# A change to a kernel

A Trainium2 kernel in Tile. Each change is traced through the code before it is run; then its result is given, and at the end why.

## The inputs

From the reference program:

~~~python
D_MODEL = 1024
BATCH = 1
SEQ = 256
DEPTH = 2
MLA_HEADS = 4
QK_NOPE_DIM = 128
QK_ROPE_DIM = 64
QK_HEAD_DIM = QK_NOPE_DIM + QK_ROPE_DIM
V_HEAD_DIM = 128
Q_LORA_RANK = 256
KV_LORA_RANK = 128
ROPE_THETA = 10000.0
SB_HEADS = 4
SB_HEAD_DIM = 128
D_FF = 2816
CONV_WIDTH = 3
BLOCK_Q = 128
SUB = 16
N_SUB = BLOCK_Q // SUB
EPS = 1e-6
N_MOD = 6
MLA_WIDTH = MLA_HEADS * V_HEAD_DIM
SB_WIDTH = SB_HEADS * SB_HEAD_DIM
IN_SPLITS = (Q_LORA_RANK, KV_LORA_RANK, QK_ROPE_DIM, SB_WIDTH, SB_WIDTH, SB_WIDTH, D_MODEL, D_MODEL)
D_IN = sum(IN_SPLITS)
IN_SPLIT_POINTS = [sum(IN_SPLITS[:i + 1]) for i in range(len(IN_SPLITS) - 1)]
GRID_W = 64
CTX_LEN = 256
HEAD_DIM = 64
N_HEADS_A = 8
N_KV_A = 2
N_HEADS_B = 8
N_KV_B = 2
BRANCH_WIDTH = 512
CONV_K = 3
WINDOW = 128
Q_BLOCK = 128
N_BRANCH = 3
N_EXPERTS = 16
EXPERT_HIDDEN = 1024
CAPACITY_FACTOR = 2
ROPE_BASE = 10000.0
NEG_INF = -1e30
KV_A = N_KV_A * HEAD_DIM
KV_B = N_KV_B * HEAD_DIM
KV_END = 2 * KV_A + 2 * KV_B
def setup_inputs(seed=0):
    out = dict(first_inputs(seed))
    for name, value in second_inputs(seed + 1).items():
        if name != "x":
            out[name + "_2"] = value
    return out
def setup_inputs(seed=0):
    import zlib
    import numpy as np
    out = dict(_drawn_inputs(seed))
    spreads = {}
    factors = {'g_norm1': 7.918,
     'b_in': 6.365,
     'g_q_lat': 8.0,
     'g_kv_lat': 8.0,
     'g_q_head': 8.0,
     'g_k_head': 8.0,
     'g_norm2': 5.15,
     'b_conv': 5.183,
     'ctx_2': 2.939,
     'g_mix_2': 5.053,
     'g_ffn_2': 17.013,
     'qg_a_2': 38.721,
     'kg_a_2': 37.868,
     'qg_b_2': 50.464,
     'kg_b_2': 58.255,
     'sink_b_2': 8.0}
    for name, (base, spread) in spreads.items():
        noise = np.random.default_rng([zlib.crc32(name.encode()), seed]).standard_normal(out[name].shape)
        drawn = base * np.exp(spread * noise) if base else spread * noise
        out[name] = __import__('jax').numpy.asarray(drawn.astype(out[name].dtype))
    for name, factor in factors.items():
        out[name] = (out[name] * factor).astype(out[name].dtype)
    return out
~~~

## The kernel

This version passes the check below. Parts that the changes do not touch are left out, as marked.

~~~python
import math
from contextlib import ExitStack
import numpy as np
import concourse.bass as bass
import concourse.tile as tile
from concourse import mybir
F32 = mybir.dt.float32
F32R = mybir.dt.float32r
I32 = mybir.dt.int32
AF = mybir.ActivationFunctionType
OP = mybir.AluOpType
AX = mybir.AxisListType
PSUM = bass.MemoryType.PSUM
P = 128
S = 256
D = 1024
KT = D // P
DEPTH = 2
DFF = 2816
EPS = 1e-6
NEG = -1e30
N_EXP = 16
CAP = 32
GE = 4
NW = 5
N8 = 6
CONST_WIDTHS = [
# ... lines 28 to 33 left out
CONST_AT = {}
# ... lines 35 to 38 left out
NCONST = _at
def shape_constants():
# ... lines 41 to 76 left out
    c["halfpi"][:] = math.pi / 2
    c["one"][:] = 1.0
    return np.ascontiguousarray(np.concatenate([c[n] for n, _ in CONST_WIDTHS + CONST_WIDTHS2], axis=1).astype(np.float32))
class Kernel:
    def __init__(self, tc, ctx, io, out, consts):
        self.tc, self.nc, self.io, self.out = tc, tc.nc, io, out
        self.n = 0
        self.one = ctx.enter_context(tc.tile_pool(name="one", bufs=1))
        self.sb = ctx.enter_context(tc.tile_pool(name="sb", bufs=1))
        self.ps = ctx.enter_context(tc.tile_pool(name="ps", bufs=1, space=PSUM))
        self.cst = self.one.tile([P, NCONST], F32, name="cst")
        self.nc.sync.dma_start(self.cst, consts[:, :NCONST])
        self.consts = consts
        self.rt = self.one.tile([P, 2, S], F32, name="rope")
        self.fill = []
        self.wsel = 0
    def c(self, name):
        a, w = CONST_AT[name]
        return self.cst[:, a:a + w]
    def t(self, shape, tag, bufs, dt=F32):
        self.n += 1
        return self.sb.tile(list(shape), dt, name=f"{tag}_{self.n}", tag=tag, bufs=bufs)
    def k8(self, shape, dt=F32):
        return self.t(shape, "k8", N8, dt)
    def k4(self, shape, dt=F32):
        return self.t(shape, "k4", 5, dt)
    def k2(self, shape, dt=F32):
        return self.t(shape, "k2", 5, dt)
    def k1(self, shape, dt=F32):
        return self.t(shape, "k1", 9, dt)
    def tiny(self, shape, dt=F32):
        return self.t(shape, "tiny", 24, dt)
    def wh(self, shape, dt=F32R):
        return self.t(shape, "wh", 2, dt)
    def wl(self, shape, dt=F32R):
        return self.t(shape, "wl", 2, dt)
    def mm(self, shape=(P, 512)):
        self.n += 1
        return self.ps.tile(list(shape), F32, name=f"mm_{self.n}", tag="mm", bufs=2)
    def dd(self, shape=(P, S)):
        self.n += 1
        return self.ps.tile(list(shape), F32, name=f"dd_{self.n}", tag="dd", bufs=2)
    def acc(self, shape=(P, 512)):
        self.n += 1
        return self.ps.tile(list(shape), F32, name=f"acc_{self.n}", tag="acc", bufs=3)
    def filler(self, n):
        for _ in range(n):
            if not self.fill:
                return
            self.fill.pop(0)()
    def drain(self):
        self.filler(len(self.fill))
    def wload(self, src, k0, nk, c0, nc_, tag="w"):
        t = self.t([P, nk, nc_], tag, {"w": NW, "k8": N8, "pt": 2}.get(tag, 1))
        self.nc.sync.dma_start(t, src[k0 * P:(k0 + nk) * P, c0:c0 + nc_].rearrange("(k p) n -> p k n", p=P))
        return t
    def wload_pairs(self, src, k0, nk, c0, nc_):
        t = self.t([P, nk, nc_], "w", NW)
        for f in range(2):
            r = f * 256 + k0 * 64
            self.nc.sync.dma_start(t[f * 64:(f + 1) * 64],
                                   src[r:r + nk * 64, c0:c0 + nc_].rearrange("(k p) n -> p k n", p=64))
        return t
    def split(self, src, h, l):
        self.nc.scalar.copy(h, src)
        self.nc.vector.tensor_tensor(l, src, h.bitcast(F32), op=OP.subtract)
    def wsplit(self, shape, parts):
        h, l = self.wh(shape), self.wl(shape)
        for src, put in parts:
            self.split(src, put(h), put(l))
        return h, l
    def wsplit1(self, src, shape):
        return self.wsplit(shape, [(src, lambda t: t)])
    def mm3(self, ps, w, x, first=True, last=True, group=False):
        ops = []
        for k in range(len(w)):
            (wh, wl), (xh, xl) = w[k], x[k]
            ops += [(wh, xh), (wh, xl), (wl, xh)]
        for i, (a, b) in enumerate(ops):
            self.nc.tensor.matmul(ps, a, b, start=first and i == 0, stop=last and i == len(ops) - 1,
                                  skip_group_check=group)
    def fm(self, ps, w, x, **kw):
        wh, wl = w
        xh, xl = x
        kn = wh.shape[1]
        self.mm3(ps, [(wh[:, k], wl[:, k]) for k in range(kn)], [(xh[:, k], xl[:, k]) for k in range(kn)], **kw)
    def table(self, name):
        self.pre = self.nc.scalar.preload_act_table_set(name)
    def rsqrt(self, ps, n, scale, shape=None):
        nc = self.nc
        big = n > 256
        mk = self.k2 if big else self.k1
        y = mk([P, n])
        v = mk([P, n])
        u = mk([P, n])
        if shape is None:
            f = lambda a: a
        else:
            f = lambda a: a.rearrange("p (a b) -> p a b", a=shape[0])
        nc.scalar.activation(f(y), ps, AF.Ln, bias=self.c("eps"), scale=scale)
        nc.vector.tensor_scalar(f(v), ps, scale, EPS, op0=OP.mult, op1=OP.add)
        nc.scalar.activation(y, y, AF.Exp, scale=-0.5)
        nc.vector.tensor_tensor(u, y, y, op=OP.mult)
        nc.vector.scalar_tensor_tensor(u, u, -0.5, v, op0=OP.mult, op1=OP.mult)
        nc.vector.scalar_tensor_tensor(y, u, 1.5, y, op0=OP.add, op1=OP.mult)
        return y
    def to_fm(self, src_dram, dst):
        nc = self.nc
        tm = self.k8([P, 2, D])
        nc.sync.dma_start(tm, src_dram.rearrange("(t p) d -> p t d", p=P))
        for t in range(2):
            for g in range(2):
                ps = self.mm((P, 4, P))
                for i in range(4):
                    k = 4 * g + i
                    nc.tensor.transpose(ps[:, i], tm[:, t, k * P:(k + 1) * P], self.c("ident"))
                nc.vector.tensor_copy(dst[:, 4 * g:4 * g + 4, t * P:(t + 1) * P], ps)
    def rows_to_cols(self, n, pieces, name):
        nc = self.nc
        r = self.t([P, P], "rows", 2)
        for row, col, src, rows, cols in pieces:
            nc.sync.dma_start(r[row:row + rows, col:col + cols], src.rearrange("(r c) -> r c", c=cols))
        ps = self.mm((P, P))
        nc.tensor.transpose(ps[:, :n], r[:n], self.c("ident")[:n, :n])
        o = self.t([P, n], name, 2)
        nc.vector.tensor_copy(o, ps[:, :n])
        return o
    def setup(self):
        nc, io = self.nc, self.io
        r = self.t([P, P], "rows", 2)
        for i, n in enumerate(("c", "c_2", "c_ctx_2")):
            src = io[n] if n == "c_ctx_2" else io[n][0]
            nc.sync.dma_start(r[8 * i:8 * i + 8], src.rearrange("(r c) -> r c", c=P))
        nc.scalar.activation(r[:24], r[:24], AF.Silu)
        ps = self.mm((P, P))
        nc.tensor.transpose(ps[:, :24], r[:24], self.c("ident")[:24, :24])
        cc = self.one.tile([P, 24], F32, name="ccol")
        nc.vector.tensor_copy(cc, ps[:, :24])
        self.cs1 = self.one.tile([P, KT, 32], F32, name="cs1")
        self.cs2 = self.one.tile([P, KT, 32], F32, name="cs2")
# ... lines 217 to 220 left out
        self.x = self.one.tile([P, KT, S], F32, name="x_res")
    def rope_tables(self):
        nc, io = self.nc, self.io
        cos, sin = self.rt[:, 0], self.rt[:, 1]
        pi = self.k1([P, S], I32)
        nc.sync.dma_start(pi, io["positions"].to_broadcast([P, S]))
# ... lines 227 to 233 left out
        c2 = 2031.0 / 2.0 ** 20
        c3 = 2 * math.pi - c1 - c2
        for v in (c1, c2, c3):
            nc.vector.scalar_tensor_tensor(a, b, -v, a, op0=OP.mult, op1=OP.add)
        lim = 3.1415925
        nc.vector.tensor_scalar(a, a, lim, -lim, op0=OP.min, op1=OP.max)
        nc.scalar.activation(sin, a, AF.Sin)
        nc.vector.scalar_tensor_tensor(b, a, -1.0, a, op0=OP.mult, op1=OP.max)
        nc.scalar.activation(cos, b, AF.Sin, bias=self.c("halfpi"), scale=-1.0)
    def ada(self, name, w, cs, bias, ns):
        mod = self.t([P, ns, 48], name, 2)
        state = {}
        def chunk(b, k):
            def go():
                nc = self.nc
                t = self.t([P, 2048], "w", NW)
                nc.sync.dma_start(t, w[k * P:(k + 1) * P, b * 2048:(b + 1) * 2048])
                if k == 0:
                    self.n += 1
                    state[b] = self.ps.tile([P, 512], F32, name=f"ad_{self.n}", tag="ad", bufs=1)
                for g in range(4):
                    nc.tensor.matmul(state[b][32 * g:32 * g + 32], cs[:, k], t[:, g * 512:(g + 1) * 512],
                                     start=k == 0, stop=k == KT - 1)
                if k == KT - 1:
                    r = self.k2([P, 512])
                    nc.vector.tensor_copy(r, state[b])
                    ps = self.mm((P, 4, 4, 2))
                    for j in range(4):
                        nc.tensor.matmul(ps[:, j], r[:, j * P:(j + 1) * P], self.c("sel"), start=True, stop=True)
                    for s in range(ns):
                        o = mod[:, s, 16 * b:16 * b + 16].rearrange("p (g j) -> p j g", j=4)
                        i = bias[:, 16 * b:16 * b + 16].rearrange("p (g j) -> p j g", j=4)
                        nc.vector.tensor_tensor(o, ps[:, :, :, s], i, op=OP.add)
            return go
        return mod, [chunk(b, k) for b in range(3) for k in range(KT)]
    def norm(self, x, a, b):
        nc = self.nc
        ps = self.mm((P, S))
        for k in range(KT):
            sq = self.k1([P, S])
            nc.scalar.activation(sq, x[:, k], AF.Square)
            nc.tensor.matmul(ps, self.c("ones"), sq, start=k == 0, stop=k == KT - 1)
        r = self.rsqrt(ps, S, 1.0 / D)
        for k in range(KT):
            h = self.k1([P, S])
            nc.vector.tensor_tensor(h, x[:, k], r, op=OP.mult)
            yield k, h, a[:, k:k + 1], b[:, k:k + 1]
    def norm_hl(self, x, a, b):
        nc = self.nc
        hh = self.t([P, KT, S], "hh", 1, F32R)
        hl = self.t([P, KT, S], "hl", 1, F32R)
        for k, h, ak, bk in self.norm(x, a, b):
            nc.vector.tensor_scalar(h, h, ak, bk, op0=OP.mult, op1=OP.add)
            self.split(h, hh[:, k], hl[:, k])
        return hh, hl
    def scale_cols(self, g, sc):
        a = self.tiny([P, KT])
        self.nc.vector.scalar_tensor_tensor(a, sc, 1.0, g, op0=OP.add, op1=OP.mult)
        return a
    def half(self, src, n):
        a = self.tiny([P, n])
        self.nc.vector.tensor_scalar(a, src, 0.5, None, op0=OP.mult)
        return a
# ... lines 297 to 311 left out
        c3 = self.rows_to_cols(88, [(0, 0, wc[4 * DFF:6 * DFF], 44, P), (44, 0, v("b_conv"), 44, P)], "c3")
        return c1, c2, c3
    def first_layer(self, l, cols, mod, then):
        nc, io = self.nc, self.io
        c1, c2, c3 = cols
# ... lines 317 to 319 left out
        hh, hl = h = self.norm_hl(x, self.scale_cols(c1[:, 48:56], m[:, 8:16]), m[:, 0:8])
        bias = lambda i: c1[:, 64 + i:65 + i]
        gates_b = self.half(c1[:, 80:96], 16)
        def proj(w, j):
            ps = self.dd()
            self.fm(ps, self.wsplit1(w[:, :, j * P:(j + 1) * P], [P, KT, P]), h)
            return ps
        w = self.wload(w_in, 0, KT, 0, 256)
        ql = self.k2([P, 2, S])
        pq = self.mm((P, S))
        for j in range(2):
            ps = proj(w, j)
            nc.scalar.activation(ql[:, j], ps, AF.Identity, bias=bias(j))
            sq = self.k1([P, S])
            nc.scalar.activation(sq, ps, AF.Square, bias=bias(j))
            nc.tensor.matmul(pq, self.c("ones"), sq, start=j == 0, stop=j == 1)
        rq = self.rsqrt(pq, S, 1.0 / 256)
        qnh, qnl = self.k2([P, 2, S], F32R), self.k2([P, 2, S], F32R)
        for j in range(2):
            q = self.k1([P, S])
            nc.vector.scalar_tensor_tensor(q, ql[:, j], c1[:, 96 + j:97 + j], rq, op0=OP.mult, op1=OP.mult)
            self.split(q, qnh[:, j], qnl[:, j])
        w = self.wload(w_in, 0, KT, 256, 192)
        ps = proj(w, 0)
        kl, sq = self.k1([P, S]), self.k1([P, S])
        nc.scalar.activation(kl, ps, AF.Identity, bias=bias(2))
        nc.scalar.activation(sq, ps, AF.Square, bias=bias(2))
        pk = self.mm((P, S))
        nc.tensor.matmul(pk, self.c("ones"), sq, start=True, stop=True)
        rk = self.rsqrt(pk, S, 1.0 / 128)
        knh, knl = self.k1([P, 1, S], F32R), self.k1([P, 1, S], F32R)
        q = self.k1([P, S])
        nc.vector.scalar_tensor_tensor(q, kl, c1[:, 98:99], rk, op0=OP.mult, op1=OP.mult)
        self.split(q, knh[:, 0], knl[:, 0])
        wk = self.wsplit([P, KT, P], [(w[:, :, P:P + 64], lambda t, a=a: t[:, :, a:a + 64]) for a in (0, 64)])
        ps = self.dd()
        self.fm(ps, wk, h)
        kr, krsq = self.k1([P, S]), self.k1([P, S])
        nc.scalar.activation(kr, ps, AF.Identity, bias=bias(3))
        nc.scalar.activation(krsq, ps, AF.Square, bias=bias(3))
        nc.vector.tensor_scalar(kr, kr, c1[:, 102:103], None, op0=OP.mult)
        kr = self.rope(kr, None, self.rt[:, 0], self.rt[:, 1])
        wq = self.wload(io["w_uq"][l], 0, 2, 0, 768)
        wqv = wq.rearrange("p k (h e) -> p k h e", h=4)
        qk = self.k8([P, 2, 4, S])
        qn, kn = qk[:, 0], qk[:, 1]
# ... lines 366 to 370 left out
                                       for k in range(2)])
        sqr = []
        for p in range(2):
            ps = self.dd()
            self.fm(ps, [a[:, :, p * P:(p + 1) * P] for a in wr], (qnh, qnl))
            sq = self.k1([P, S])
            nc.scalar.activation(sq, ps, AF.Square)
            nc.vector.tensor_scalar(qr[:, p], ps, c1[:, 100:101], None, op0=OP.mult)
            sqr.append(sq)
        for hd in range(4):
            ps = self.dd()
            self.fm(ps, [a[:, :, hd * P:(hd + 1) * P] for a in wn], (qnh, qnl))
            sq = self.k1([P, S])
            nc.scalar.activation(sq, ps, AF.Square)
            nc.vector.tensor_scalar(qn[:, hd], ps, c1[:, 99:100], None, op0=OP.mult)
            o = psq[hd // 2][:, hd % 2]
            nc.tensor.matmul(o, self.c("ones"), sq, start=True, stop=False)
            nc.tensor.matmul(o, self.c("ones_bot" if hd % 2 else "ones_top"), sqr[hd // 2], start=False, stop=True)
        qr = self.rope(qr, 2, self.rt[:, 0], self.rt[:, 1])
        for p in range(2):
# ... lines 391 to 402 left out
        nc.gpsimd.memset(krp, 0.0)
        psk = [self.acc((P, 2, S)) for _ in range(2)]
        for hd in range(4):
            ps = self.dd()
            self.fm(ps, [a[:, :, hd * P:(hd + 1) * P] for a in wn], (knh, knl))
            sq = self.k1([P, S])
            nc.scalar.activation(sq, ps, AF.Square)
            nc.vector.tensor_scalar(kn[:, hd], ps, c1[:, 101:102], None, op0=OP.mult)
            o = psk[hd // 2][:, hd % 2]
            nc.tensor.matmul(o, self.c("ones"), sq, start=True, stop=False)
            nc.tensor.matmul(o, self.c("ones_top"), krsq, start=False, stop=True)
        for t in range(2):
            ps = self.mm()
            self.mm3(ps, [(knh[:, 0, t * P:(t + 1) * P], knl[:, 0, t * P:(t + 1) * P])], [(wv[0][:, 0], wv[1][:, 0])])
            nc.scalar.copy(v_mla[:, t], ps)
        for p in range(2):
            r = self.rsqrt(psk[p], 512, 1.0 / 192, (2, S)).rearrange("p (a b) -> p a b", a=2)
            nc.vector.tensor_tensor(kn[:, 2 * p:2 * p + 2], kn[:, 2 * p:2 * p + 2], r, op=OP.mult)
            for f in range(2):
                a = slice(64 * f, 64 * f + 64)
                nc.vector.tensor_tensor(krp[a, 2 * p + f], kr[a], r[a, f], op=OP.mult)
        qks = self.k8([P, 2, 4, S])
        qs, ks = qks[:, 0], qks[:, 1]
        for dst, b0, c0 in ((qs, 4, 448), (ks, 8, 960)):
            for cc in range(2):
                w = self.wload(w_in, 0, KT, c0 + 256 * cc, 256)
                for j in range(2):
                    ps = proj(w, j)
                    i = 2 * cc + j
                    nc.scalar.activation(dst[:, i], ps, AF.Identity, bias=bias(b0 + i))
        ym = self.k8([P, 2, 4, S], F32R)
        self.mla_attention(qn, qr, kn, krp, v_mla, ym)
        bv = self.k2([P, 512])
        nc.sync.dma_start(bv, io["b_in"][l:l + 1, 1472:1984].to_broadcast([P, 512]))
        vs = self.k4([P, 2, 512])
        for cc in range(2):
# ... lines 439 to 445 left out
        self.sb_attention(qs, ks, vs, ysb)
        gt = [self.t([P, 8, S], "pt", 2) for _ in range(2)]
        for g in range(8):
            w = self.wload(w_in, 0, KT, 1984 + 256 * g, 256)
            for j in range(2):
                i = 2 * g + j
                ps = proj(w, j)
                nc.scalar.activation(gt[i // 8][:, i % 8], ps, AF.Tanh, bias=gates_b[:, i:i + 1], scale=0.5)
            self.filler(2)
        mh = self.t([P, KT, S], "hh", 1, F32R)
        ml = self.t([P, KT, S], "hl", 1, F32R)
        for g in range(2):
            wb = [self.wload(io[n][l], 0, 4, 512 * g, 512) for n in ("w_branch_mla", "w_branch_sb")]
            for j in range(4):
                i = 4 * g + j
                tt = []
                for b, y in ((0, ym), (1, ysb)):
# ... lines 463 to 465 left out
                    u = self.k1([P, S])
                    nc.vector.scalar_tensor_tensor(u, gt[b][:, i], 1.0, ps, op0=OP.add, op1=OP.mult)
                    tt.append(u)
                nc.vector.tensor_tensor(tt[0], tt[0], tt[1], op=OP.add)
# ... lines 470 to 477 left out
    def tokens(self, ps, w, hh, hl):
        for f in range(2):
            ws = self.wsplit1(w[:, 4 * f:4 * f + 4], [P, 4, w.shape[2]])
            for t in range(2):
                a = slice(t * P, (t + 1) * P)
                self.mm3(ps[t], [(hh[:, 4 * f + k, a], hl[:, 4 * f + k, a]) for k in range(4)],
                         [(ws[0][:, k], ws[1][:, k]) for k in range(4)], first=f == 0, last=f == 1)
    def out_proj(self, w_out, merged, gate, x):
        for g in range(4):
            w = self.wload(w_out, 0, KT, 256 * g, 256)
            for j in range(2):
                i = 2 * g + j
                ps = self.dd()
                self.fm(ps, self.wsplit1(w[:, :, j * P:(j + 1) * P], [P, KT, P]), merged)
                self.nc.vector.scalar_tensor_tensor(x[:, i], ps, gate[:, i:i + 1], x[:, i], op0=OP.mult, op1=OP.add)
    def rope(self, q, n, cos, sin):
        nc = self.nc
        if n is None:
            ps = self.mm((P, S))
            o, u = self.k1([P, S]), self.k1([P, S])
            nc.tensor.matmul(ps, self.c("rot"), q, start=True, stop=True)
        else:
            ps = self.mm((P, n, S))
            o, u = self.k2([P, n, S]), self.k2([P, n, S])
            nc.tensor.matmul(ps, self.c("rot"), q, start=True, stop=True)
            cos, sin = (a[:, None, :].to_broadcast([P, n, S]) for a in (cos, sin))
        nc.vector.tensor_tensor(o, q, cos, op=OP.mult)
        nc.vector.tensor_tensor(u, ps, sin, op=OP.mult)
        nc.vector.tensor_tensor(o, o, u, op=OP.add)
        return o
    def mla_attention(self, qn, qr, kn, krp, v, y):
        nc = self.nc
        sc = 192.0 ** -0.5
        for hd in range(4):
            ps = self.acc()
            for i, (o, n) in enumerate(((0, P), (P, S))):
                a = slice(i * P, (i + 1) * P)
                dst = ps[:, o:o + n]
                nc.tensor.matmul(dst, qn[:, hd, a], kn[:, hd, 0:n], start=True, stop=False, skip_group_check=True)
                nc.tensor.matmul(dst, qr[:, hd // 2, a], krp[:, hd, 0:n], start=False, stop=False,
                                 skip_group_check=True)
                nc.tensor.matmul(ps[:, o + n - P:o + n], self.c("ident"), self.c("mask_m"), start=False, stop=True,
                                 skip_group_check=True)
            mx, sm = self.tiny([P, 2]), self.tiny([P, 2])
            e = self.k2([P, 384])
            for i, (o, n) in enumerate(((0, P), (P, S))):
                nc.vector.reduce_max(mx[:, i:i + 1], ps[:, o:o + n], axis=AX.X)
            nc.vector.tensor_scalar(mx, mx, -sc, None, op0=OP.mult)
            for i, (o, n) in enumerate(((0, P), (P, S))):
                nc.scalar.activation(e[:, o:o + n], ps[:, o:o + n], AF.Exp, bias=mx[:, i:i + 1], scale=sc,
                                     accum_out=sm[:, i:i + 1])
            nc.vector.reciprocal(sm, sm)
            for i, (o, n) in enumerate(((0, P), (P, S))):
                nc.vector.tensor_scalar(e[:, o:o + n], e[:, o:o + n], sm[:, i:i + 1], None, op0=OP.mult)
            pt = self.mm()
            for i in range(3):
                nc.tensor.transpose(pt[:, i * P:(i + 1) * P], e[:, (0, 1, 2)[i] * P:(i + 1) * P], self.c("ident"))
            et = self.k2([P, 384])
            nc.scalar.copy(et, pt[:, :384])
            po = self.mm((P, S))
            b = slice(hd * P, (hd + 1) * P)
            nc.tensor.matmul(po, v[:, 0, b], et[:, 0:S], start=True, stop=False)
            nc.tensor.matmul(po[:, P:S], v[:, 1, b], et[:, S:384], start=False, stop=True)
            self.split(po, y[:, 0, hd], y[:, 1, hd])
    def sb_attention(self, q, k, v, y):
        nc = self.nc
        sc = 128.0 ** -0.5
        diag = lambda t: t.rearrange("p (a b) -> p a b", b=P)[:, 0:3:2]
        both = lambda n: self.c(n)[:, None, :].to_broadcast([P, 2, P])
        for hd in range(4):
            ps = self.acc()
            nc.tensor.matmul(ps[:, 0:S], k[:, hd, 0:P], q[:, hd], start=True, stop=True, skip_group_check=True)
            nc.tensor.matmul(ps[:, S:384], k[:, hd, P:S], q[:, hd, P:S], start=True, stop=True, skip_group_check=True)
            z, e, sp = (self.k2([P, 384]) for _ in range(3))
            nc.scalar.activation(z, ps[:, :384], AF.Copy, scale=sc)
            nc.scalar.activation(e, ps[:, :384], AF.Abs, scale=sc)
            nc.scalar.activation(e, e, AF.Exp, scale=-1.0)
            nc.scalar.activation(e, e, AF.Ln, bias=self.c("one"))
            nc.vector.scalar_tensor_tensor(sp, z, 0.0, e, op0=OP.max, op1=OP.add)
            nc.vector.tensor_tensor(diag(sp), diag(sp), both("keep"), op=OP.mult)
            nc.vector.tensor_tensor(diag(z), diag(z), both("mask_s"), op=OP.add)
            pc = self.acc()
            nc.tensor.matmul(pc[:, 0:S], self.c("ntri"), sp[:, 0:S], start=True, stop=False, skip_group_check=True)
            nc.tensor.matmul(pc[:, P:S], self.c("nones"), sp[:, S:384], start=False, stop=True, skip_group_check=True)
            nc.tensor.matmul(pc[:, S:384], self.c("ntri"), sp[:, S:384], start=True, stop=True, skip_group_check=True)
            nc.vector.tensor_tensor(z, z, pc[:, :384], op=OP.add)
            nc.scalar.activation(z, z, AF.Exp)
            po = self.mm((P, S))
            b = slice(hd * P, (hd + 1) * P)
            nc.tensor.matmul(po, v[:, 0, b], z[:, 0:S], start=True, stop=False)
            nc.tensor.matmul(po[:, P:S], v[:, 1, b], z[:, S:384], start=False, stop=True)
            self.split(po, y[:, 0, hd], y[:, 1, hd])
    def ffn(self, l, h, c2, c3, gate):
        nc, io = self.nc, self.io
        up, down = io["w_up"][l], io["w_down"][l]
        NT = DFF // P
        accs = [self.acc((P, 2, S)) for _ in range(3)] + [self.mm((P, 2, S))]
        late = []
        def conv(w, j, i):
            ps = self.dd()
            self.fm(ps, self.wsplit1(w[:, :, j * P:(j + 1) * P], [P, KT, P]), h)
            o = self.k1([P, S])
            nc.scalar.activation(o, ps, AF.Identity, bias=c3[:, 44 + i:45 + i], scale=c3[:, i:i + 1])
            for tap, d in ((1, 1), (0, 2)):
                nc.vector.scalar_tensor_tensor(o[:, d:], ps[:, :S - d], c2[:, 44 * tap + i:44 * tap + i + 1], o[:, d:],
                                               op0=OP.mult, op1=OP.add)
            return o
        def lower(i, w, j, g):
            def go():
                ws = self.wsplit1(w[:, j].rearrange("p (m n) -> p m n", m=KT), [P, KT, P])
                for mi in range(KT):
                    self.mm3(accs[mi // 2][:, mi % 2], [(ws[0][:, mi], ws[1][:, mi])], [g],
                             first=i == 0 and mi % 2 == 0, last=i == NT - 1, group=True)
            return go
        for ch in range(NT // 2):
            wa = self.wload(up, 0, KT, 256 * ch, 256)
            wv = self.wload(up, 0, KT, DFF + 256 * ch, 256)
            wd = self.wload(down, 2 * ch, 2, 0, D)
            for j in range(2):
                i = 2 * ch + j
                a = conv(wa, j, i)
                nc.scalar.activation(a, a, AF.Silu)
                v = conv(wv, j, NT + i)
                nc.vector.tensor_tensor(a, a, v, op=OP.mult)
                g = self.k1([P, S], F32R), self.k1([P, S], F32R)
                self.split(a, *g)
                late.append(lower(i, wd, j, g))
                if len(late) > 1:
# ... lines 606 to 611 left out
    def cols2(self, l):
# ... lines 613 to 618 left out
        c = self.rows_to_cols(80, pieces, "c4")
        sink = self.t([P, 8], "sink", 2)
        self.nc.sync.dma_start(sink, io["sink_b_2"][l:l + 1].to_broadcast([P, 8]))
        nsink = self.t([P, 8], "nsink", 2)
        self.nc.vector.tensor_scalar(nsink, sink, -1.0, None, op0=OP.mult)
        wr = self.t([P, KT, N_EXP], "wr", 2)
        self.nc.sync.dma_start(wr, io["w_router_2"][l].rearrange("(k p) e -> p k e", p=P))
        return c, sink, nsink, wr
    def head_norm(self, ps, g, rot, gain):
        nc = self.nc
        sq, q = self.k1([P, S]), self.k1([P, S])
        nc.scalar.activation(sq, ps, AF.Square)
        nc.vector.tensor_scalar(q, ps, g, gain, op0=OP.mult, op1=OP.mult)
        pr = self.mm((P, S))
        nc.tensor.matmul(pr, self.c("bd64"), sq, start=True, stop=True)
        r = self.rsqrt(pr, S, 1.0 / 64)
        if rot:
            q = self.rope(q, None, self.rt[:, 0], self.rt[:, 1])
        return q, r
# ... lines 638 to 655 left out
    def attend(self, br, s, q, kk, vv, sinks, o):
# ... lines 657 to 659 left out
        sink, nsink = sinks
        for mt in range(4):
            pt = self.t([P, 2, len(kts), S], "pt", 2)
            for f in range(2):
                hd = 4 * f + mt
                for qb in range(2):
                    ps = self.acc()
                    mask = br == 1 and s == 0
                    nc.tensor.matmul(ps[:, :n], q[:, mt, qb * P:(qb + 1) * P], kk[:, br, f, lo:512],
                                     start=True, stop=not mask, skip_group_check=True)
                    if mask:
                        b = slice(P, S) if qb == 0 else slice(0, P)
                        nc.tensor.matmul(ps[:, b], self.c("ident"), self.c("mask_m" if qb == 0 else "mask_u"),
                                         start=False, stop=True, skip_group_check=True)
                    mx, sm = self.tiny([P, 1]), self.tiny([P, 1])
                    nc.vector.tensor_reduce(mx, ps[:, :n], axis=AX.X, op=OP.max, negate=True)
                    if br == 1:
                        es = self.tiny([P, 1])
                        nc.vector.tensor_tensor(mx, mx, nsink[:, hd:hd + 1], op=OP.min)
                        nc.scalar.activation(es, mx, AF.Exp, bias=sink[:, hd:hd + 1])
                    e = self.k2([P, n])
                    nc.scalar.activation(e, ps[:, :n], AF.Exp, bias=mx, accum_out=sm)
                    if br == 1:
                        nc.vector.tensor_tensor(sm, sm, es, op=OP.add)
                    nc.vector.reciprocal(sm, sm)
                    nc.vector.tensor_scalar(e, e, sm, None, op0=OP.mult)
                    pp = self.mm((P, len(kts), P))
                    for i in range(len(kts)):
                        nc.tensor.transpose(pp[:, i], e[:, i * P:(i + 1) * P], self.c("ident"))
                    dst = pt[:, f, :, qb * P:(qb + 1) * P]
                    if qb:
                        nc.scalar.copy(dst, pp)
                    else:
                        nc.vector.tensor_copy(dst, pp)
            po = self.mm((P, S))
            for i, kt in enumerate(kts):
# ... lines 696 to 699 left out
    def mixer(self, l, s, x, mod, cols, kk, vv, kv_only=False, then=None):
        nc, io = self.nc, self.io
        c, sink, nsink, _ = cols
# ... lines 703 to 709 left out
        for br in range(2):
# ... lines 711 to 721 left out
            outs[br] = self.k8([P, 2, 4, S], F32R)
            self.attend(br, s, q, kk, vv, (sink, nsink), outs[br])
        def proj(c0, done):
            for cc in range(2):
                w = self.wload(w_in, 0, KT, c0 + 256 * cc, 256)
                for j in range(2):
                    ps = self.dd()
                    self.fm(ps, self.wsplit1(w[:, :, j * P:(j + 1) * P], [P, KT, P]), h)
                    done(2 * cc + j, ps)
        u, cv = self.k4([P, 4, S]), self.k4([P, 4, S])
        outs[2] = self.k8([P, 2, 4, S], F32R)
        def conv_c(j, ps):
            nc.scalar.copy(u[:, j], ps)
        def conv_x(j, ps):
            nc.vector.tensor_tensor(u[:, j], u[:, j], ps, op=OP.mult)
            tap = lambda i: c[:, 68 + 4 * i + j:69 + 4 * i + j]
            nc.scalar.activation(cv[:, j], u[:, j], AF.Copy, scale=tap(1))
            nc.vector.scalar_tensor_tensor(cv[:, j, 1:], u[:, j, :S - 1], tap(0), cv[:, j, 1:], op0=OP.mult, op1=OP.add)
            nc.vector.scalar_tensor_tensor(cv[:, j, :S - 1], u[:, j, 1:], tap(2), cv[:, j, :S - 1],
                                           op0=OP.mult, op1=OP.add)
        def conv_b(j, ps):
            nc.vector.tensor_tensor(cv[:, j], cv[:, j], ps, op=OP.mult)
            self.split(cv[:, j], outs[2][:, 0, j], outs[2][:, 1, j])
        proj(2048, conv_c)
        proj(2560, conv_x)
        proj(1536, conv_b)
        merged = self.k8([P, KT, S])
        for n, br in enumerate((2, 0, 1)):
            for g in range(4):
                w = self.wload(w_in, 0, KT, 3072 + D * br + 256 * g, 256)
                if g % 2 == 0:
                    wo = (self.wload if br == 2 else self.wload_pairs)(wb[br], 0, 4, 256 * g, 512)
                gates = []
                for j in range(2):
                    ps = self.dd()
                    self.fm(ps, self.wsplit1(w[:, :, j * P:(j + 1) * P], [P, KT, P]), h)
                    t = self.k1([P, S])
                    nc.scalar.activation(t, ps, AF.Tanh, scale=0.5)
                    gates.append(t)
                for j in range(2):
                    i = 2 * g + j
                    b = slice(i % 4 * P, i % 4 * P + P)
                    ps = self.dd()
                    self.fm(ps, self.wsplit1(wo[:, :, b], [P, 4, P]), (outs[br][:, 0], outs[br][:, 1]))
# ... lines 766 to 777 left out
    def route(self, s, x, mod, cols):
# ... lines 779 to 789 left out
        ps = self.mm((P, 2, N_EXP))
        for t in range(2):
            nc.tensor.transpose(ps[:, t], lt[:, t * P:(t + 1) * P], ident[:N_EXP, :N_EXP])
        mx, aff = self.tiny([P, 2]), self.k1([P, 2, N_EXP])
        wide = lambda a: a[:, :, None].to_broadcast([P, 2, N_EXP])
        nc.vector.tensor_reduce(mx, ps, axis=AX.X, op=OP.max)
        nc.vector.tensor_tensor(aff, ps, wide(mx), op=OP.subtract)
        nc.scalar.activation(aff, aff, AF.Exp)
        nc.vector.tensor_reduce(mx, aff, axis=AX.X, op=OP.add)
        nc.vector.reciprocal(mx, mx)
        nc.vector.tensor_tensor(aff, aff, wide(mx), op=OP.mult)
        ps = self.mm((N_EXP, S))
        for t in range(2):
            nc.tensor.transpose(ps[:, t * P:(t + 1) * P], aff[:, t], ident)
        sa = self.sa[s]
        at = sa[:N_EXP, S:2 * S]
# ... lines 806 to 814 left out
        gt, eq, px = (self.k1([N_EXP, S]) for _ in range(3))
        need = self.tiny([N_EXP, 1])
        nc.vector.tensor_scalar(gt, at, thr, None, op0=OP.is_gt)
        nc.vector.tensor_scalar(eq, at, thr, None, op0=OP.is_equal)
        nc.vector.tensor_reduce(need, gt, axis=AX.X, op=OP.add)
# ... lines 820 to 824 left out
        nc.vector.tensor_tensor(gt, gt, eq, op=OP.add)
        nc.vector.tensor_tensor_scan(px, ones, gt, 0.0, op0=OP.mult, op1=OP.add)
        sl = sa[:N_EXP, 0:S]
        nc.vector.tensor_tensor(sl, gt, px, op=OP.mult)
        ps = self.mm((P, 2, N_EXP))
# ... lines 830 to 860 left out
            nc.vector.scalar_tensor_tensor(g[:, i], ps[:, :S], self.c("slot"), u, op0=OP.is_equal, op1=OP.mult)
        return xs, g
    def experts(self, l, groups):
# ... lines 864 to 866 left out
        def product(which, gi, lhs):
            accs = [[self.acc(), self.acc()], [self.acc(), self.mm()]][:ns]
            for kp in range(4):
                tiles = []
                for e in range(GE):
                    self.wsel += 1
                    tiles.append(self.wload(ws[which][GE * gi + e], 2 * kp, 2, 0, 1024, tag=self.ring[self.wsel % len(self.ring)]))
                for s in range(ns):
                    for k in range(2):
                        for n in range(2):
                            for e in range(GE):
                                nc.tensor.matmul(accs[s][n][32 * e:32 * e + 32], lhs(s, 2 * kp + k, e),
                                                 tiles[e][:, k, 512 * n:512 * n + 512],
                                                 start=kp == 0 and k == 0, stop=kp == 3 and k == 1,
                                                 skip_group_check=True)
            return accs
        for gi in range(N_EXP // GE):
            pick = lambda s, k, e: groups[s][2][k // 4][:, k % 4, (GE * gi + e) * CAP:(GE * gi + e + 1) * CAP]
            acts, actt = [], []
            pa = product(0, gi, pick)
            for s in range(ns):
                a = self.wh([P, D], F32)
                for n in range(2):
                    nc.scalar.activation(a[:, 512 * n:512 * n + 512], pa[s][n], AF.Silu)
                acts.append(a)
            pu = product(1, gi, pick)
            for s in range(ns):
                tt = self.wl([P, KT, P], F32)
                for n in range(2):
                    a = acts[s][:, 512 * n:512 * n + 512]
# ... lines 897 to 912 left out
    def second(self, n2, prep):
        nc = self.nc
        nc.sync.dma_start(self.rt, self.consts[:, NCONST:].rearrange("p (a b) -> p a b", a=2))
        self.sa = [self.one.tile([P, 2 * S], F32, name=f"sa{i}") for i in range(1)] * 2
# ... lines 917 to 926 left out
            def pick(s, x):
                xs, g = self.route(s, x, mod, cols)
                groups.append((x, mod[:, s, 40:48], xs, g))
# ... lines 930 to 934 left out
    def store(self):
        nc = self.nc
        for t in range(2):
            tm = self.k4([P, D])
            for g in range(2):
                ps = self.mm((P, 4, P))
                for i in range(4):
                    k = 4 * g + i
                    nc.tensor.transpose(ps[:, i], self.x[:, k, t * P:(t + 1) * P], self.c("ident"))
                nc.vector.tensor_copy(tm[:, 512 * g:512 * g + 512], ps.rearrange("p a b -> p (a b)"))
            nc.sync.dma_start(self.out[t * P:(t + 1) * P], tm)
# ... lines 946 to 952 left out
        def prep(i):
            if i in done or i >= len(plans):
                return
            name, ns, l = plans[i]
            cols = k.cols1(l) if ns == 1 else k.cols2(l)
            w = io["w_ada"][l] if ns == 1 else io["w_ada_2"][l]
            bias = cols[0][:, 0:48]
            mod, q = k.ada(name, w, k.cs1 if ns == 1 else k.cs2, bias, ns)
            k.fill += q
            done[i] = mod, cols
        def begin(i):
            prep(i)
            k.drain()
            prep(i + 1)
            return done[i]
# ... lines 968 to 979 left out
_INS = ["x", "c", "positions", "w_ada", "b_ada", "g_norm1", "w_in", "b_in", "g_q_lat", "w_uq", "g_kv_lat", "w_ukv",
# ... lines 981 to 983 left out
def kernel(**inputs):
# ... lines 985 to 988 left out
    def give(name, a):
        arrays[f"in_{name}_dram"] = a
        return nc.dram_tensor(f"in_{name}_dram", a.shape, mybir.dt.from_np(a.dtype), kind="ExternalInput").ap()
# ... lines 992 to 994 left out
    out = nc.dram_tensor("out_0_dram", (S, D), F32, kind="ExternalOutput").ap()
# ... lines 996 to 1000 left out
~~~

## The check

Each version is built for the chip and then run in the instruction-level simulator with its race detector on. The run must end, and the outputs must be finite and agree with the reference within bounds. A version can fail by a data race, a semaphore race, a deadlock, NaN or inf, wrong values, a read of memory that it has not written, or a refusal by the build. The simulator fills memory that was never written with NaN and refuses most reads of bytes that still belong to an earlier tile. Tile gives a tile its slot at its first write; tiles of one tag take their slots in the order in which the code first writes them, while other ready work may be reordered; a deadlock over slots is found when the kernel is built.

## Change 1, to the kernel above

~~~diff
--- before.py
+++ after.py
@@ -90,6 +90,7 @@
         self.rt = self.one.tile([P, 2, S], F32, name="rope")
         self.fill = []
         self.wsel = 0
+        self.table, self.last = None, None
     def c(self, name):
         a, w = CONST_AT[name]
         return self.cst[:, a:a + w]
@@ -160,8 +161,27 @@
         xh, xl = x
         kn = wh.shape[1]
         self.mm3(ps, [(wh[:, k], wl[:, k]) for k in range(kn)], [(xh[:, k], xl[:, k]) for k in range(kn)], **kw)
-    def table(self, name):
-        self.pre = self.nc.scalar.preload_act_table_set(name)
+    def act(self, out, in_, func, **kw):
+        pre = None
+        if func == AF.Ln and self.table != "ln_exp":
+            pre = self.nc.scalar.preload_act_table_set("natural_log_exp_and_others")
+            if self.last is not None:
+                self.order(self.last, pre)
+            self.table = "ln_exp"
+        elif func == AF.Tanh or (func == AF.Exp and self.table != "ln_exp"):
+            self.table = "exp"
+        elif func in (AF.Silu, AF.Sin):
+            self.table = "silu"
+        i = self.nc.scalar.activation(out, in_, func, **kw)
+        if pre is not None:
+            self.order(pre, i)
+        if func in (AF.Ln, AF.Exp, AF.Tanh, AF.Silu, AF.Sin):
+            self.last = i
+        return i
+    def order(self, a, b):
+        a, b = (getattr(i, "ins", i) for i in (a, b))
+        self.tc.add_manual_dep(a, b.name, mybir.DependencyInfo(mybir.DependencyClass.NoSync, mybir.DependencyReason.DATA),
+                               reason="table order")
     def rsqrt(self, ps, n, scale, shape=None):
         nc = self.nc
         big = n > 256
@@ -173,9 +193,9 @@
             f = lambda a: a
         else:
             f = lambda a: a.rearrange("p (a b) -> p a b", a=shape[0])
-        nc.scalar.activation(f(y), ps, AF.Ln, bias=self.c("eps"), scale=scale)
+        self.act(f(y), ps, AF.Ln, bias=self.c("eps"), scale=scale)
         nc.vector.tensor_scalar(f(v), ps, scale, EPS, op0=OP.mult, op1=OP.add)
-        nc.scalar.activation(y, y, AF.Exp, scale=-0.5)
+        self.act(y, y, AF.Exp, scale=-0.5)
         nc.vector.tensor_tensor(u, y, y, op=OP.mult)
         nc.vector.scalar_tensor_tensor(u, u, -0.5, v, op0=OP.mult, op1=OP.mult)
         nc.vector.scalar_tensor_tensor(y, u, 1.5, y, op0=OP.add, op1=OP.mult)
@@ -207,7 +227,7 @@
         for i, n in enumerate(("c", "c_2", "c_ctx_2")):
             src = io[n] if n == "c_ctx_2" else io[n][0]
             nc.sync.dma_start(r[8 * i:8 * i + 8], src.rearrange("(r c) -> r c", c=P))
-        nc.scalar.activation(r[:24], r[:24], AF.Silu)
+        self.act(r[:24], r[:24], AF.Silu)
         ps = self.mm((P, P))
         nc.tensor.transpose(ps[:, :24], r[:24], self.c("ident")[:24, :24])
         cc = self.one.tile([P, 24], F32, name="ccol")
@@ -237,9 +257,9 @@
             nc.vector.scalar_tensor_tensor(a, b, -v, a, op0=OP.mult, op1=OP.add)
         lim = 3.1415925
         nc.vector.tensor_scalar(a, a, lim, -lim, op0=OP.min, op1=OP.max)
-        nc.scalar.activation(sin, a, AF.Sin)
+        self.act(sin, a, AF.Sin)
         nc.vector.scalar_tensor_tensor(b, a, -1.0, a, op0=OP.mult, op1=OP.max)
-        nc.scalar.activation(cos, b, AF.Sin, bias=self.c("halfpi"), scale=-1.0)
+        self.act(cos, b, AF.Sin, bias=self.c("halfpi"), scale=-1.0)
     def ada(self, name, w, cs, bias, ns):
         mod = self.t([P, ns, 48], name, 2)
         state = {}
@@ -271,7 +291,7 @@
         ps = self.mm((P, S))
         for k in range(KT):
             sq = self.k1([P, S])
-            nc.scalar.activation(sq, x[:, k], AF.Square)
+            self.act(sq, x[:, k], AF.Square)
             nc.tensor.matmul(ps, self.c("ones"), sq, start=k == 0, stop=k == KT - 1)
         r = self.rsqrt(ps, S, 1.0 / D)
         for k in range(KT):
@@ -329,9 +349,9 @@
         pq = self.mm((P, S))
         for j in range(2):
             ps = proj(w, j)
-            nc.scalar.activation(ql[:, j], ps, AF.Identity, bias=bias(j))
+            self.act(ql[:, j], ps, AF.Identity, bias=bias(j))
             sq = self.k1([P, S])
-            nc.scalar.activation(sq, ps, AF.Square, bias=bias(j))
+            self.act(sq, ps, AF.Square, bias=bias(j))
             nc.tensor.matmul(pq, self.c("ones"), sq, start=j == 0, stop=j == 1)
         rq = self.rsqrt(pq, S, 1.0 / 256)
         qnh, qnl = self.k2([P, 2, S], F32R), self.k2([P, 2, S], F32R)
@@ -342,8 +362,8 @@
         w = self.wload(w_in, 0, KT, 256, 192)
         ps = proj(w, 0)
         kl, sq = self.k1([P, S]), self.k1([P, S])
-        nc.scalar.activation(kl, ps, AF.Identity, bias=bias(2))
-        nc.scalar.activation(sq, ps, AF.Square, bias=bias(2))
+        self.act(kl, ps, AF.Identity, bias=bias(2))
+        self.act(sq, ps, AF.Square, bias=bias(2))
         pk = self.mm((P, S))
         nc.tensor.matmul(pk, self.c("ones"), sq, start=True, stop=True)
         rk = self.rsqrt(pk, S, 1.0 / 128)
@@ -355,8 +375,8 @@
         ps = self.dd()
         self.fm(ps, wk, h)
         kr, krsq = self.k1([P, S]), self.k1([P, S])
-        nc.scalar.activation(kr, ps, AF.Identity, bias=bias(3))
-        nc.scalar.activation(krsq, ps, AF.Square, bias=bias(3))
+        self.act(kr, ps, AF.Identity, bias=bias(3))
+        self.act(krsq, ps, AF.Square, bias=bias(3))
         nc.vector.tensor_scalar(kr, kr, c1[:, 102:103], None, op0=OP.mult)
         kr = self.rope(kr, None, self.rt[:, 0], self.rt[:, 1])
         wq = self.wload(io["w_uq"][l], 0, 2, 0, 768)
@@ -374,14 +394,14 @@
             ps = self.dd()
             self.fm(ps, [a[:, :, p * P:(p + 1) * P] for a in wr], (qnh, qnl))
             sq = self.k1([P, S])
-            nc.scalar.activation(sq, ps, AF.Square)
+            self.act(sq, ps, AF.Square)
             nc.vector.tensor_scalar(qr[:, p], ps, c1[:, 100:101], None, op0=OP.mult)
             sqr.append(sq)
         for hd in range(4):
             ps = self.dd()
             self.fm(ps, [a[:, :, hd * P:(hd + 1) * P] for a in wn], (qnh, qnl))
             sq = self.k1([P, S])
-            nc.scalar.activation(sq, ps, AF.Square)
+            self.act(sq, ps, AF.Square)
             nc.vector.tensor_scalar(qn[:, hd], ps, c1[:, 99:100], None, op0=OP.mult)
             o = psq[hd // 2][:, hd % 2]
             nc.tensor.matmul(o, self.c("ones"), sq, start=True, stop=False)
@@ -406,7 +426,7 @@
             ps = self.dd()
             self.fm(ps, [a[:, :, hd * P:(hd + 1) * P] for a in wn], (knh, knl))
             sq = self.k1([P, S])
-            nc.scalar.activation(sq, ps, AF.Square)
+            self.act(sq, ps, AF.Square)
             nc.vector.tensor_scalar(kn[:, hd], ps, c1[:, 101:102], None, op0=OP.mult)
             o = psk[hd // 2][:, hd % 2]
             nc.tensor.matmul(o, self.c("ones"), sq, start=True, stop=False)
@@ -429,7 +449,7 @@
                 for j in range(2):
                     ps = proj(w, j)
                     i = 2 * cc + j
-                    nc.scalar.activation(dst[:, i], ps, AF.Identity, bias=bias(b0 + i))
+                    self.act(dst[:, i], ps, AF.Identity, bias=bias(b0 + i))
         ym = self.k8([P, 2, 4, S], F32R)
         self.mla_attention(qn, qr, kn, krp, v_mla, ym)
         bv = self.k2([P, 512])
@@ -450,7 +470,7 @@
             for j in range(2):
                 i = 2 * g + j
                 ps = proj(w, j)
-                nc.scalar.activation(gt[i // 8][:, i % 8], ps, AF.Tanh, bias=gates_b[:, i:i + 1], scale=0.5)
+                self.act(gt[i // 8][:, i % 8], ps, AF.Tanh, bias=gates_b[:, i:i + 1], scale=0.5)
             self.filler(2)
         mh = self.t([P, KT, S], "hh", 1, F32R)
         ml = self.t([P, KT, S], "hl", 1, F32R)
@@ -524,7 +544,7 @@
                 nc.vector.reduce_max(mx[:, i:i + 1], ps[:, o:o + n], axis=AX.X)
             nc.vector.tensor_scalar(mx, mx, -sc, None, op0=OP.mult)
             for i, (o, n) in enumerate(((0, P), (P, S))):
-                nc.scalar.activation(e[:, o:o + n], ps[:, o:o + n], AF.Exp, bias=mx[:, i:i + 1], scale=sc,
+                self.act(e[:, o:o + n], ps[:, o:o + n], AF.Exp, bias=mx[:, i:i + 1], scale=sc,
                                      accum_out=sm[:, i:i + 1])
             nc.vector.reciprocal(sm, sm)
             for i, (o, n) in enumerate(((0, P), (P, S))):
@@ -549,10 +569,10 @@
             nc.tensor.matmul(ps[:, 0:S], k[:, hd, 0:P], q[:, hd], start=True, stop=True, skip_group_check=True)
             nc.tensor.matmul(ps[:, S:384], k[:, hd, P:S], q[:, hd, P:S], start=True, stop=True, skip_group_check=True)
             z, e, sp = (self.k2([P, 384]) for _ in range(3))
-            nc.scalar.activation(z, ps[:, :384], AF.Copy, scale=sc)
-            nc.scalar.activation(e, ps[:, :384], AF.Abs, scale=sc)
-            nc.scalar.activation(e, e, AF.Exp, scale=-1.0)
-            nc.scalar.activation(e, e, AF.Ln, bias=self.c("one"))
+            self.act(z, ps[:, :384], AF.Copy, scale=sc)
+            self.act(e, ps[:, :384], AF.Abs, scale=sc)
+            self.act(e, e, AF.Exp, scale=-1.0)
+            self.act(e, e, AF.Ln, bias=self.c("one"))
             nc.vector.scalar_tensor_tensor(sp, z, 0.0, e, op0=OP.max, op1=OP.add)
             nc.vector.tensor_tensor(diag(sp), diag(sp), both("keep"), op=OP.mult)
             nc.vector.tensor_tensor(diag(z), diag(z), both("mask_s"), op=OP.add)
@@ -561,7 +581,7 @@
             nc.tensor.matmul(pc[:, P:S], self.c("nones"), sp[:, S:384], start=False, stop=True, skip_group_check=True)
             nc.tensor.matmul(pc[:, S:384], self.c("ntri"), sp[:, S:384], start=True, stop=True, skip_group_check=True)
             nc.vector.tensor_tensor(z, z, pc[:, :384], op=OP.add)
-            nc.scalar.activation(z, z, AF.Exp)
+            self.act(z, z, AF.Exp)
             po = self.mm((P, S))
             b = slice(hd * P, (hd + 1) * P)
             nc.tensor.matmul(po, v[:, 0, b], z[:, 0:S], start=True, stop=False)
@@ -577,7 +597,7 @@
             ps = self.dd()
             self.fm(ps, self.wsplit1(w[:, :, j * P:(j + 1) * P], [P, KT, P]), h)
             o = self.k1([P, S])
-            nc.scalar.activation(o, ps, AF.Identity, bias=c3[:, 44 + i:45 + i], scale=c3[:, i:i + 1])
+            self.act(o, ps, AF.Identity, bias=c3[:, 44 + i:45 + i], scale=c3[:, i:i + 1])
             for tap, d in ((1, 1), (0, 2)):
                 nc.vector.scalar_tensor_tensor(o[:, d:], ps[:, :S - d], c2[:, 44 * tap + i:44 * tap + i + 1], o[:, d:],
                                                op0=OP.mult, op1=OP.add)
@@ -596,7 +616,7 @@
             for j in range(2):
                 i = 2 * ch + j
                 a = conv(wa, j, i)
-                nc.scalar.activation(a, a, AF.Silu)
+                self.act(a, a, AF.Silu)
                 v = conv(wv, j, NT + i)
                 nc.vector.tensor_tensor(a, a, v, op=OP.mult)
                 g = self.k1([P, S], F32R), self.k1([P, S], F32R)
@@ -627,7 +647,7 @@
     def head_norm(self, ps, g, rot, gain):
         nc = self.nc
         sq, q = self.k1([P, S]), self.k1([P, S])
-        nc.scalar.activation(sq, ps, AF.Square)
+        self.act(sq, ps, AF.Square)
         nc.vector.tensor_scalar(q, ps, g, gain, op0=OP.mult, op1=OP.mult)
         pr = self.mm((P, S))
         nc.tensor.matmul(pr, self.c("bd64"), sq, start=True, stop=True)
@@ -676,9 +696,9 @@
                     if br == 1:
                         es = self.tiny([P, 1])
                         nc.vector.tensor_tensor(mx, mx, nsink[:, hd:hd + 1], op=OP.min)
-                        nc.scalar.activation(es, mx, AF.Exp, bias=sink[:, hd:hd + 1])
+                        self.act(es, mx, AF.Exp, bias=sink[:, hd:hd + 1])
                     e = self.k2([P, n])
-                    nc.scalar.activation(e, ps[:, :n], AF.Exp, bias=mx, accum_out=sm)
+                    self.act(e, ps[:, :n], AF.Exp, bias=mx, accum_out=sm)
                     if br == 1:
                         nc.vector.tensor_tensor(sm, sm, es, op=OP.add)
                     nc.vector.reciprocal(sm, sm)
@@ -735,7 +755,7 @@
         def conv_x(j, ps):
             nc.vector.tensor_tensor(u[:, j], u[:, j], ps, op=OP.mult)
             tap = lambda i: c[:, 68 + 4 * i + j:69 + 4 * i + j]
-            nc.scalar.activation(cv[:, j], u[:, j], AF.Copy, scale=tap(1))
+            self.act(cv[:, j], u[:, j], AF.Copy, scale=tap(1))
             nc.vector.scalar_tensor_tensor(cv[:, j, 1:], u[:, j, :S - 1], tap(0), cv[:, j, 1:], op0=OP.mult, op1=OP.add)
             nc.vector.scalar_tensor_tensor(cv[:, j, :S - 1], u[:, j, 1:], tap(2), cv[:, j, :S - 1],
                                            op0=OP.mult, op1=OP.add)
@@ -756,7 +776,7 @@
                     ps = self.dd()
                     self.fm(ps, self.wsplit1(w[:, :, j * P:(j + 1) * P], [P, KT, P]), h)
                     t = self.k1([P, S])
-                    nc.scalar.activation(t, ps, AF.Tanh, scale=0.5)
+                    self.act(t, ps, AF.Tanh, scale=0.5)
                     gates.append(t)
                 for j in range(2):
                     i = 2 * g + j
@@ -794,7 +814,7 @@
         wide = lambda a: a[:, :, None].to_broadcast([P, 2, N_EXP])
         nc.vector.tensor_reduce(mx, ps, axis=AX.X, op=OP.max)
         nc.vector.tensor_tensor(aff, ps, wide(mx), op=OP.subtract)
-        nc.scalar.activation(aff, aff, AF.Exp)
+        self.act(aff, aff, AF.Exp)
         nc.vector.tensor_reduce(mx, aff, axis=AX.X, op=OP.add)
         nc.vector.reciprocal(mx, mx)
         nc.vector.tensor_tensor(aff, aff, wide(mx), op=OP.mult)
@@ -887,7 +907,7 @@
             for s in range(ns):
                 a = self.wh([P, D], F32)
                 for n in range(2):
-                    nc.scalar.activation(a[:, 512 * n:512 * n + 512], pa[s][n], AF.Silu)
+                    self.act(a[:, 512 * n:512 * n + 512], pa[s][n], AF.Silu)
                 acts.append(a)
             pu = product(1, gi, pick)
             for s in range(ns):
~~~

### Trace

**Step 1. The hunks, in order.**
- `__init__`: `self.table, self.last = None, None`, two Python fields. No memory.
- After `fm`: the method `table` goes. `act` and `order` come. `act` emits at most one extra ScalarE instruction, `preload_act_table_set("natural_log_exp_and_others")`, and up to two manual edges around it.
- `rsqrt`: Ln and Exp go through `self.act`; tiles `y`, `v`, `u` of tag k1 or k2 are unchanged.
- `setup`: Silu on `r[:24]`. `rope_tables`: the two Sin calls.
- `norm`, `first_layer`: Square, Identity and Tanh calls; same operands, `bias` and `scale`.
- `mla_attention`: Exp with `accum_out`, passed through `**kw`.
- `sb_attention`: Copy, Abs, Exp, Ln, and the later Exp.
- `ffn`: Identity and Silu. `head_norm`: Square. `attend`: two Exps.
- `mixer`: Copy with `scale=tap(1)`, and Tanh. `route`: Exp. `experts`: Silu.
- No pool tag, buffer count, shape, PSUM bank or index changes.

**Step 2. Does forwarding alter any operand?** `i = self.nc.scalar.activation(out, in_, func, **kw)` passes the three positional arguments and every keyword. All converted calls give three positional arguments. In `mla_attention` the keywords are `bias=mx[:, i:i + 1]`, `scale=sc`, `accum_out=sm[:, i:i + 1]`. In `attend` they are `bias=mx, accum_out=sm`. Values, tiles and first writes are as before, so nothing arithmetic moves.

**Step 3. Does the name `table` collide?** The instance field `self.table` now holds None or a string. A remaining call `self.table("...")` would raise a TypeError. No printed line calls it. `cols1`, `rope_tables`, `second` and others are partly left out; nothing is assumed about them.

**Step 4. Is the active table set right for each function?** The field `self.table` follows trace order, while independent ScalarE work may be reordered. Suspicion: could a function run with a set that lacks it? The Trainium skill's ScalarE page says that the back end places a load before each activation that needs one, and that a missing entry gives a wrong result without a fault. The tracking only decides where an extra preload goes; it suppresses no load of the back end. `preload_act_table_set` was already named by the old method, with one string argument. No wrong value follows from here.

**Step 5. Which calls create edges?** Trips by hand. `setup` runs Silu: `self.table = "silu"`, and `self.last` becomes that Silu. `rope_tables` runs two Sins: `last` becomes a Sin if that runs next. The first `rsqrt` then meets `func == AF.Ln and self.table != "ln_exp"`: `pre` is emitted, `self.order(self.last, pre)` is called, then the Ln `i`, then `self.order(pre, i)`. The Exp of the same `rsqrt` sees "ln_exp", so no branch is taken and `last` becomes that Exp.

In `first_layer`, the later `rsqrt` calls, `mla_attention` and `sb_attention` all stay on "ln_exp". `sb_attention` runs Exp, then Ln, and makes no preload. The gate loop runs 16 Tanhs: `self.table = "exp"`, and `last` ends as the sixteenth, which writes `gt[1][:, 7]`. The next Ln in trace order makes a second `pre` and edges involving that Tanh. In `ffn`, 22 Silus follow, and the next layer's Ln makes a third.

**Step 6. Which end of the edge waits?** The call is `self.tc.add_manual_dep(a, b.name, mybir.DependencyInfo(...NoSync, ...DATA), reason="table order")`, with parameters `from_inst` and `to_inst.name`. The intention is "a, then b". The question is whether the edge from a to b makes b wait on a, or a wait on b. The same tool's `issue_after(ins)` queues a block's instructions behind `ins`, and it does so with "a NoSync edge to `ins` from each instruction the block traces". There the edge runs from the instruction that comes later to the one that it follows. So `from_inst` is the dependent, and `to_inst`, named only by its string, is what it depends on. The shape of the call agrees: the object that is passed carries the dependency, and its predecessor is given by name.

Under that reading `order(self.last, pre)` makes `last` wait for `pre`, and `order(pre, i)` makes `pre` wait for the Ln. Both edges are backwards against the trace.

**Step 7. Does the reversed pair close a cycle?**
First trip: Sin waits on `pre`, and `pre` waits on the Ln of `norm`. That Ln reads `ps` from the `ones` matmuls over squares of `x`, which no Sin feeds. There is no data cycle here by itself.

Middle trip: the sixteenth Tanh waits on `pre`, and `pre` waits on the next Ln. The Tanh result is read by `nc.vector.scalar_tensor_tensor(u, gt[b][:, i], 1.0, ps, ...)`, `u` goes into `tt[0]`, and `tt[0]` belongs to the merge for which `mh` and `ml` are allocated. `out_proj` takes `merged` and writes `x[:, i]`. The next Ln is in a `norm` whose Squares read `x[:, k]`. The lines that join these (470 to 477, and the ends of `first_layer` and `ffn`) are left out, but the functions' own operands give this direction: Tanh, merge, `x`, Square, matmul, Ln. With Ln before `pre` and `pre` before Tanh, the ring is closed.

Last trip of layer 0: the last Silu of `ffn` feeds `g`, `lower`, `accs` and so the residual that the next norm's Ln reads. That is the same ring.

**Step 8. Would the NoSync class remove the wait?** NoSync emits no semaphore, but the edge exists to enforce an ordering in the scheduler. Both instructions are on ScalarE, whose queue the skill's PSUM page gives as strict FIFO. An instruction that must be scheduled after its own consumer can never become ready. The cycle therefore stands without any semaphore.

**Step 9. The other reading.** If `from_inst` were the earlier one, all edges would point forwards in trace order: `last`, `pre`, Ln. Since program order is then a valid order and tags are first written in that order, no slot cycle would arise, and no value would change. That reading conflicts with the wording quoted in step 6.

**Step 10. Remaining places.** `getattr(i, "ins", i)` unwraps a returned wrapper or keeps the instruction; the printed lines do not show the return type of the preload. No memory is read earlier than before, no PSUM access is added, and the `preload` touches no tile.

**Step 11. Weighing.** The riskiest matter is the edge direction in `order`. On the reading that the wording for `issue_after` supports, the Tanh ring is certain on every schedule and would be met while the build schedules. A leftover call of `table` stays unseen and is not counted. The forecast is a deadlock, with the forward reading of the edge as the main way to pass.

Verdict before the run: it deadlocks (chance of passing: 42 in 100).

### Result

The version deadlocked.

~~~text
DeadlockException: Deadlock detected!
Tile dd_400_2224 (needed by I-2229, InstMatmult from kernel.py::157) is waiting for a slot of tag 'dd' of pool 'ps' (bufs=2); all of that tag's slots are held by dd_321_1832, dd_396_2202.
Tile wh_408_2287 (needed by I-2289, InstTensorCopy from kernel.py::142) is waiting for a slot of tag 'wh' of pool 'sb' (bufs=2); all of that tag's slots are held by wh_401_2225, wh_404_2255.
Tile w_466_2591 (needed by I-2592, InstDMACopy from kernel.py::132) is waiting for a slot of tag 'w' of pool 'sb' (bufs=5); all of that tag's slots are held by w_406_2284, w_413_2346, w_420_2408, w_464_2587, w_465_2589.
If the tiles on a line above must be live at the same time, raise bufs= for their tag or give some of them another tag.
  line 1016, in kernel: with tile.TileContext(nc) as tc:
~~~

## Trying a fix

Steps 6 and 7 found this: `order` passes its ends reversed. dd_321_1832 likely awaits the sixteenth Tanh, and dd_396_2202 the merge behind it; dd_400, wh_408 and w_466 then queue in `out_proj` and `ffn`. Swapping the ends in `order` mends both calls.

~~~diff
--- before.py
+++ after.py
@@ -181,5 +181,5 @@
     def order(self, a, b):
         a, b = (getattr(i, "ins", i) for i in (a, b))
-        self.tc.add_manual_dep(a, b.name, mybir.DependencyInfo(mybir.DependencyClass.NoSync, mybir.DependencyReason.DATA),
+        self.tc.add_manual_dep(b, a.name, mybir.DependencyInfo(mybir.DependencyClass.NoSync, mybir.DependencyReason.DATA),
                                reason="table order")
     def rsqrt(self, ps, n, scale, shape=None):
~~~

With the ends swapped, `pre` follows `last` and the Ln follows `pre`, so every added edge points the way the trace runs and closes no ring. No tile, slot count or operand changes. The build had already traced the kernel, so a leftover `table` call is unlikely. The remaining risk is that the new scheduling order exposes another fault behind the deadlock; that weighs little. Chance of passing: 92 in 100.

The patched version passed the check.

The run confirms that swapping the ends in `order` is enough for the check; the patched version was not run on a chip. The patch cures the fault and gives up no part of the change: the preloads and both edges stay. The message names each waiting tile and the instruction that needs it, but not the function that asked for it; tying `dd_321` and `dd_396` to the Tanh and the merge, and `dd_400`, `wh_408` and `w_466` to `out_proj` and `ffn`, rests partly on left-out lines.

## Why change 1 failed

In `add_manual_dep` the instruction passed first waits for the one named second. The rule is read from the wording for `issue_after`, and the passing swap bears it out. Before the change these lines had no manual edge: data dependencies alone ordered a gate Tanh before the Ln that its result feeds.

On a chip. The build stops while the instructions are being ordered, so no program exists and nothing reaches a chip.

The trace in hindsight. Step 6 decided it, reading the edge direction from the `issue_after` wording, and steps 7 and 8 hold with it: the ring closes, and the NoSync class does not remove it. Step 7 rested partly on left-out lines for the merge and the end of `ffn`. The passing patched version settles the direction that step 6 inferred, against the forward reading of step 9. Step 3's doubt about a remaining call of `self.table` is settled too: the patched version passes with that field unchanged. The trace did not name the `dd` slots through which the ring shows itself.

To carry over. When a change adds manual scheduling edges, check which argument is the dependent and which the predecessor, then follow one edge through the data flow to see whether an instruction is made to wait for one that depends on it, directly or through others. A slot message with one very old holder can be such a ring and not a shortage of buffers.
